# A change to a kernel

A Trainium2 kernel in raw Bass for eight cores. Each change is traced through the code before it is run; then its result is given, and at the end why.

## The inputs

From the reference program:

~~~python
D_MODEL = 1024
BATCH = 1
SEQ = 512
DEPTH = 1
CHUNK = 64
Q_BLOCK = 128
HEAD_DIM = 64
N_HEADS_FOX = D_MODEL // (2 * HEAD_DIM)
N_HEADS_DIFF = D_MODEL // (2 * HEAD_DIM)
FOX_WIDTH = N_HEADS_FOX * HEAD_DIM
DIFF_WIDTH = N_HEADS_DIFF * HEAD_DIM
MIX_WIDTH = FOX_WIDTH + DIFF_WIDTH
DIFF_HALF = HEAD_DIM // 2
IN_PROJ_WIDTH = 3 * FOX_WIDTH + N_HEADS_FOX + 3 * DIFF_WIDTH
REL_BUCKETS = 32
REL_MAX_DIST = 128
PLE_DIM = 256
PEER_HEADS = 8
PEER_N_KEYS = 128
PEER_N_EXPERTS = PEER_N_KEYS * PEER_N_KEYS
PEER_KEY_DIM = 256
PEER_TOPK = 16
PEER_TOKEN_BLOCK = 128
EPS = 1e-6
NEG_INF = -1e30
kernel_name = "fox_diffattn_peer_hybrid_layer"
_drawn_inputs = setup_inputs
def setup_inputs(seed: int = 0) -> dict:
    key = jax.random.key(seed)
    ks = jax.random.split(key, 32)
    nrm = lambda k, shape, scale: jax.random.normal(k, shape, jnp.float32) * scale
    gain = lambda k, shape: 1.0 + 0.1 * jax.random.normal(k, shape, jnp.float32)
    return {
        "x": nrm(ks[0], (BATCH, SEQ, D_MODEL), 1.0),
        "p": nrm(ks[1], (DEPTH, BATCH, SEQ, PLE_DIM), 1.0),
        "mix_norm": gain(ks[2], (DEPTH, D_MODEL)),
        "w_in": nrm(ks[3], (DEPTH, D_MODEL, IN_PROJ_WIDTH), D_MODEL ** -0.5),
        "b_f": 3.0 + 0.5 * jax.random.normal(ks[4], (DEPTH, N_HEADS_FOX), jnp.float32),
        "fox_q_gain": gain(ks[5], (DEPTH, HEAD_DIM)),
        "fox_k_gain": gain(ks[6], (DEPTH, HEAD_DIM)),
        "diff_q_gain": gain(ks[7], (DEPTH, DIFF_HALF)),
        "diff_k_gain": gain(ks[8], (DEPTH, DIFF_HALF)),
        "lambda_q1": nrm(ks[9], (DEPTH, DIFF_HALF), 0.1),
        "lambda_k1": nrm(ks[10], (DEPTH, DIFF_HALF), 0.1),
        "lambda_q2": nrm(ks[11], (DEPTH, DIFF_HALF), 0.1),
        "lambda_k2": nrm(ks[12], (DEPTH, DIFF_HALF), 0.1),
        "diff_sub_gain": gain(ks[13], (DEPTH, HEAD_DIM)),
        "rel_bias_table": nrm(ks[14], (REL_BUCKETS, N_HEADS_DIFF), 0.5),
        "w_out": nrm(ks[15], (DEPTH, MIX_WIDTH, D_MODEL), MIX_WIDTH ** -0.5),
        "peer_norm": gain(ks[16], (DEPTH, D_MODEL)),
        "peer_w_query": nrm(ks[17], (DEPTH, D_MODEL, PEER_HEADS * PEER_KEY_DIM), D_MODEL ** -0.5),
        "peer_sub_keys": nrm(ks[18], (DEPTH, PEER_HEADS, 2, PEER_N_KEYS, PEER_KEY_DIM // 2),
                             (PEER_KEY_DIM // 2) ** -0.5),
        "peer_expert_in": nrm(ks[19], (DEPTH, PEER_N_EXPERTS, D_MODEL), D_MODEL ** -0.5),
        "peer_expert_out": nrm(ks[20], (DEPTH, PEER_N_EXPERTS, D_MODEL), 0.5),
        "ple_norm": gain(ks[21], (DEPTH, D_MODEL)),
        "ple_w_gate": nrm(ks[22], (DEPTH, D_MODEL, D_MODEL), D_MODEL ** -0.5),
        "ple_w_proj": nrm(ks[23], (DEPTH, PLE_DIM, D_MODEL), PLE_DIM ** -0.5),
    }
def setup_inputs(seed=0):
    import zlib
    import numpy as np
    out = dict(_drawn_inputs(seed))
    spreads = {}
    factors = {'lambda_q2': 3.573, 'ple_norm': 3.442}
    for name, (base, spread) in spreads.items():
        noise = np.random.default_rng([zlib.crc32(name.encode()), seed]).standard_normal(out[name].shape)
        drawn = base * np.exp(spread * noise) if base else spread * noise
        out[name] = __import__('jax').numpy.asarray(drawn.astype(out[name].dtype))
    for name, factor in factors.items():
        out[name] = (out[name] * factor).astype(out[name].dtype)
    return out
~~~

## The kernel

This version passes the check below. Parts that the changes do not touch are left out, as marked.

~~~python
from contextlib import ExitStack
import numpy as np
import concourse.bass as bass
from concourse import mybir
ALU = mybir.AluOpType
ACT = mybir.ActivationFunctionType
AX_X = mybir.AxisListType.X
F32 = mybir.dt.float32
F32R = mybir.dt.float32r
U32 = mybir.dt.uint32
CORES = 8
P = 128
SEQ = 512
D = 1024
OWN = SEQ // CORES
# ... lines 16 to 21 left out
TILES = SEQ // P
CHUNKS = D // P
HEAD = 64
HALF = HEAD // 2
HEADS = 8
PAIRS = HEADS // 2
# ... lines 28 to 30 left out
NEAR = MAX_DIST + OWN
# ... lines 32 to 39 left out
STEPS = HEADS // 2
ROUNDS = HEADS // QUARTERS
QUERY_BYTES = CHUNKS * 4 * KEY_DIM * 4
# ... lines 43 to 51 left out
UNITS = TILES + 2 * PAIRS + TILES
K_UNIT = TILES
VD_UNIT = TILES + 2 * PAIRS
BLOCKS = 16
K_BLOCK, VD_BLOCK = 4, 12
RAW_RING, SPLIT_RING = 3, 5
DVE_BLOCKS = (0, 1, 2, 3)
P_RING = 4
LOW_AT = 32
IDENT, MEAN64, MEAN32, SAME, IDENT2, IOTA, TURN = 0, 128, 256, 384, 512, 576, 592
CONST_COLS = 720
def slot(b):
    return (b - BLOCKS) % SPLIT_RING - 1 if (b - BLOCKS) % SPLIT_RING else SPLIT_RING - 1
def layer(nc, x_t, x, x_own_t, x_own, consts, own_masks, rows8, cols, peer_rows, lambdas, b_f, bucket_hot, rel_table,
          w_blocks, w_forget, w_q, w_out, w_query, sub_keys, experts, w_gate, w_proj, p_t, out,
          rel_flat):
    with ExitStack() as whole:
        def sem(name):
            return whole.enter_context(nc.semaphore(name))
        at = [(nc.sbuf_base + 31) // 32 * 32]
        def sb(name, shape, dtype=F32):
            size = int(np.prod(shape[1:])) * 4
            t = nc.alloc_sbuf_tensor_at(name, shape, dtype, offset=at[0])
            at[0] += (size + 31) // 32 * 32
            assert at[0] <= nc.sbuf_usable_end, (name, at[0] - nc.sbuf_usable_end)
            return t
        def sb_at(name, shape, offset, end, dtype=F32):
            size = int(np.prod(shape[1:])) * 4
            assert offset + size <= end, (name, offset + size - end)
            return nc.alloc_sbuf_tensor_at(name, shape, dtype, offset=offset)
# ... lines 82 to 88 stand in the diff
        col = sb("col", [P, 24])
        QF_G, KF_G, QD_G, KD_G, SUB_G = 0, 1, 2, 3, 4
        OWN_G = (8, 16)
        small = sb("small", [P, 76])
# ... lines 93 to 96 left out
        eps, sign = small[:, 64:65], small[:, 65:66]
# ... lines 98 to 100 left out
        inv = sb("inv", [P, 12])
        early_at = at[0]
        w_query0 = sb("w_query0", [P, CHUNKS, 2, 2 * KEY_DIM])
        early_end = at[0]
# ... lines 105 to 111 stand in the diff
        x_dup1 = sb_at("x_dup1", [P, D], sk_at, at[0])
        c_rows = sb_at("c_rows", [P, SEQ], sk_at, at[0], F32R)
        hot_raw = sb_at("hot_raw", [LOW_AT + HEADS, PAIRS * P], early_at + 7 * SEQ * 4, early_end)
        e_rows = sb_at("e_rows", [P, SEQ], early_at + 7 * SEQ * 4, early_end, F32R)
        head_hot = sb_at("head_hot", [P, PAIRS, P], sk_at + SEQ * 4, at[0], F32R)
        own_c = sb_at("own_c", [HEADS, 2, OWN], sk_at + 2 * SEQ * 4, at[0])
        rel_sb = sb_at("rel_sb", [P, REL_COLS // P, HEADS], sk_at + 2 * SEQ * 4 + P * 4, at[0])
        own_forward = sb_at("own_forward", [P, HEADS], sk_at + 2 * SEQ * 4 + P * 8, at[0])
        late_at = at[0]
        nT_hi = sb("nT_hi", [P, CHUNKS, SEQ], F32R)
        nT_lo = sb("nT_lo", [P, CHUNKS, SEQ], F32R)
# ... lines 123 to 126 left out
        near_bias = sb("near_bias", [P, NEAR, HEADS])
# ... lines 128 to 130 left out
        w_f_parts = sb_at("w_f_parts", [P, CHUNKS, P], w_p_at, at[0], F32R)
        gate_at = at[0]
        f_mask = sb("f_mask", [P, SEQ])
        q_hot = sb("q_hot", [P, 2 * PAIRS, P])
        kT = sb("kT", [P, 2, SEQ])
        k_sq_at = at[0]
        k_sq = sb("k_sq", [P, SEQ])
        k_lo = sb_at("k_lo", [P, SEQ], k_sq_at, at[0], F32R)
        k_hi = sb("k_hi", [P, SEQ], F32R)
        mean_hi = sb("mean_hi", [P, 2, P], F32R)
        k_ri = sb("k_ri", [P, SEQ])
# ... lines 142 to 144 left out
        v_sb = sb("v_sb", [P, TILES, FOX_WIDTH])
        p_at = at[0]
        p_sb = sb("p_sb", [P, P_RING, SEQ])
        lam_tmp = sb_at("lam_tmp", [P, 64], p_at, at[0])
        lam_row = sb_at("lam_row", [P, 4 * HALF], p_at + 256, at[0])
        w_f = sb_at("w_f", [P, CHUNKS, HEADS], p_at + 1024, at[0])
        bf = sb_at("bf", [HEADS, 1], p_at + 2048, at[0])
        hot = sb_at("hot", [BUCKETS, REL_COLS], p_at + 2080, at[0])
        table = sb_at("table", [BUCKETS, HEADS], p_at + 2080 + REL_COLS * 4, at[0])
        mean_diag = sb_at("mean_diag", [P, TILES, P], p_at + 3 * SEQ * 4, at[0])
        pT_at = at[0]
        pT = sb("pT", [P, PAIRS, TILES, P])
        q_sq = sb_at("q_sq", [P, 512], pT_at + 2048, at[0])
# ... lines 158 to 164 stand in the diff
        x_raw = sb("x_raw", [P, CHUNKS, X_AT + SEQ])
        x_sb = sb("x_sb", [P, TILES, D])
        wq_sb = sb_at("wq_sb", [P, CHUNKS, D], wide_at, at[0])
        w_o = sb_at("w_o", [P, CHUNKS, D], wide_at, at[0])
        end = at[0]
        at[0] = late_at
        w_query_late = sb("w_query_late", [P, STEPS - 2, CHUNKS, 2, 2 * KEY_DIM])
        turned_ring = sb_at("turned_ring", [P, 2 * (STEPS - 2), 2 * D], late_at, at[0])
        w_g_late = sb("w_g_late", [P, CHUNKS - EARLY_GATES, D])
# ... lines 174 to 181 left out
        w_query1 = sb("w_query1", [P, CHUNKS, 2, 2 * KEY_DIM])
        query_ring = sb_at("query_ring", [P, 2, 2 * D], at[0] - QUERY_BYTES, at[0])
        w_query_of = [w_query0, w_query1] + [w_query_late[:, k] for k in range(STEPS - 2)]
        w_g_first = sb_at("w_g_first", [P, D], bias_at, w_p_at)
# ... lines 186 to 221 left out
        small_in, x_in = sem("small_in"), [sem(f"x_in{i}") for i in range(TILES)]
# ... lines 223 to 225 left out
        wquery_in = [sem(f"wquery_in{k}") for k in range(STEPS)]
        sk_in, own_in, wg_in, ple_in = sem("sk_in"), sem("own_in"), sem("wg_in"), sem("ple_in")
        mask_in, late_in = sem("mask_in"), sem("late_in")
        rel_moved, bias_ready = sem("rel_moved"), sem("bias_ready")
        filled, eps_ready = sem("filled"), sem("eps_ready")
        ones_ready = sem("ones_ready")
        x_sq, x_mean, x_ln, x_ri, own_ri = sem("x_sq"), sem("x_mean"), sem("x_ln"), sem("x_ri"), sem("own_ri")
        own_ps = sem("own_ps")
# ... lines 234 to 240 stand in the diff
        f_done, f_step, c_ready, c_moved = sem("f_done"), sem("f_step"), sem("c_ready"), sem("c_moved")
        f_low = sem("f_low")
        rel_ps, rel_out = sem("rel_ps"), sem("rel_out")
        lam_step, lam_exp, scaled = sem("lam_step"), sem("lam_exp"), sem("scaled")
        proj_done, v_out = sem("proj_done"), sem("v_out")
        q_sums = sem("q_sums")
        q_ps, q_step, q_rt, q_turned, q_ready = sem("q_ps"), sem("q_step"), sem("q_rt"), sem("q_turned"), sem("q_ready")
        k_squared, k_mean, k_ln, k_inv, k_ready = (sem("k_squared"), sem("k_mean"), sem("k_ln"), sem("k_inv"),
# ... lines 249 to 251 left out
        s_done, s_far, s_max, s_neg, s_shift = sem("s_done"), sem("s_far"), sem("s_max"), sem("s_neg"), sem("s_shift")
        p_ready, t_inv, diag_ready = sem("p_ready"), sem("t_inv"), sem("diag_ready")
        pT_done, pT_ready, o_done, o_out = sem("pT_done"), sem("pT_ready"), sem("o_done"), sem("o_out")
# ... lines 255 to 269 left out
        gate_ps, gated, lifted, added, stored = sem("gate_ps"), sem("gated"), sem("lifted"), sem("added"), sem("stored")
        OUT_BANKS, MS_BANKS, TURN_BANKS, DUP_BANK, QY_BANKS = (6, 1), (7, 5), (2, 3), 3, (4, 5)
        QYT_BANK, Y_BANKS, GATE_BANKS, PLE_BANK = 6, (7, 4), (0, 1), 6
        S_BANKS, PT_BANK, PROJ_BANK, MEAN_BANK, O_BANK = (0, 1), 2, 4, 6, 7
# ... lines 274 to 282 stand in the diff
        TURNED_ORDER = (0, 2, 4, 6, 1, 3, 5, 7)
        PICKS_FROM = (0, 1, 8) + tuple(range(TOPK, PICKS, TOPK))
        COPY_AT = (14, 18)
        CHOOSE_AT = (10, 24)
# ... lines 287 to 291 left out
        def low_made(engine, b):
            if b in DVE_BLOCKS:
                engine.wait_ge(dve_lo_made, b + 2)
            else:
                engine.wait_ge(lo_made, b - K_BLOCK + 1)
        def slot_free(engine, b):
            if b < K_BLOCK - 1:
                engine.wait_ge(vf_part, b + 1)
            else:
                engine.wait_ge(proj_done, TILES if b < K_BLOCK else K_UNIT + b - K_BLOCK + 1)
        def quarter(r):
            return slice(r * GROUP, (r + 1) * GROUP)
        def columns(r):
            return slice(r * QUARTER_D, (r + 1) * QUARTER_D)
# ... lines 306 to 313 left out
        with nc.Block("layer") as block:
            @block.sync
            def _(sp):
                def load_block(b):
                    if b >= RAW_RING:
                        low_made(sp, b - RAW_RING)
                    sp.dma_start(w_raw[:, b % RAW_RING, :], w_blocks[b]).then_inc(raw_in[b % RAW_RING], 16)
# ... lines 321 to 327 left out
                def load_first_query(first, last):
                    sp.dma_start(w_query0[:, first:last].rearrange("p c s n -> p (c s n)"),
                                 w_query[0][:, first * 4 * KEY_DIM:last * 4 * KEY_DIM]).then_inc(wquery_in[0], 16)
                def load_keys(rnd):
                    half = ROUNDS * QUARTERS * KEYS
                    sp.dma_start(sk[:, rnd].rearrange("p s c n -> p (s c n)"),
                                 sub_keys[:, rnd * half:(rnd + 1) * half]).then_inc(sk_in, 16)
                def load_out_weights(k):
                    sp.dma_start(w_o[:, 2 * k:2 * k + 2, :],
                                 w_out.rearrange("(c p) n -> p c n", p=P)[:, 2 * k:2 * k + 2, :]).then_inc(wo_in[k], 16)
# ... lines 338 to 343 left out
                load_block(1)
# ... lines 345 to 347 left out
                load_block(2)
                load_turned(4, 6, 8)
                load_block(3)
                sp.dma_start(con[:], consts).then_inc(con_in, 16)
                sp.dma_start(fz[:, 5, :], rows8[:, 0:SEQ]).then_inc(small_in, 16)
                sp.dma_start(bf[:], b_f).then_inc(small_in, 16)
                for i in range(TILES):
# ... lines 355 to 357 left out
                for at_row in (0, LOW_AT):
                    sp.dma_start(hot_raw[at_row:at_row + HEADS, :], rows8[:, SEQ:]).then_inc(small_in, 16)
                load_block(K_BLOCK)
# ... lines 361 to 364 left out
                sp.wait_ge(n_lo, CHUNKS)
                sp.wait_ge(n_own_ready, 1)
                for k in range(2):
                    load_query_weights(k)
                load_block(K_BLOCK + 1)
                sp.wait_ge(x_sq, TILES)
# ... lines 371 to 390 stand in the diff
                    if b == K_BLOCK + 8:
                        sp.dma_start(w_p[:], w_proj.rearrange("(c p) n -> p c n", p=P)).then_inc(ple_in, 16)
# ... lines 393 to 410 stand in the diff
                sp.wait_ge(proj_done, UNITS)
                for k in range(2, STEPS):
                    sp.dma_start(w_query_late[:, k - 2].rearrange("p c s n -> p (c s n)"),
                                 w_query[k]).then_inc(wquery_in[k], 16)
# ... lines 415 to 420 left out
            def _(pool):
# ... lines 422 to 424 left out
                nc.gpsimd.memset(q_hot[:], 0.0).then_inc(filled, 1)
                nc.gpsimd.memset(sign[0:OWN], 1.0).then_inc(filled, 1)
# ... lines 427 to 441 left out
                low_part(K_BLOCK)
                pool.wait_ge(con_in, 16)
                nc.gpsimd.tensor_copy(mean_hi[:].rearrange("p m q -> p (m q)"),
                                      con[:, MEAN64:MEAN32 + P]).then_inc(hot_ready, 1)
# ... lines 446 to 448 left out
                pool.wait_ge(hot_ready, 2)
                nc.gpsimd.memset(e_rows[:].bitcast(F32), 0.0).then_inc(e_zero, 1)
                low_part(K_BLOCK + 1)
# ... lines 452 to 462 stand in the diff
                        low_part(b)
                pool.wait_ge(h_ps, 2)
                for j in range(PICKS):
# ... lines 466 to 469 left out
                    elif j >= FIRST_RING:
# ... lines 471 to 482 left out
            def _(pe):
# ... lines 484 to 488 left out
                def value_chunk(c):
                    b, s = c // 2, slice(c % 2 * 512, (c % 2 + 1) * 512)
# ... lines 491 to 496 left out
                    if c < CHUNKS - 1:
                        for i in range(TILES):
                            product(i, nT_hi, hi, c == 0, False)
                        pe.wait_ge(n_lo, c + 1)
                        for i in range(TILES):
# ... lines 502 to 522 left out
                def turn_means():
                    pe.wait_ge(ones_ready, 1)
                    pe.wait_ge(mean_turn, TILES)
# ... lines 526 to 529 left out
                def wide_chunk(u, c):
# ... lines 531 to 542 left out
                    pe.wait_ge(lo_made, b - K_BLOCK + 1)
# ... lines 544 to 549 left out
                    else:
                        i = u % TILES
# ... lines 552 to 557 left out
                def narrow(bank, width, chunks, weight, stationary, n_chunks=CHUNKS, first=0):
                    for c in chunks:
                        for half in range(2):
                            t = nc.tensor.matmul(banks[half * OWN:(half + 1) * OWN, bank, 0:width], stationary(c),
                                                 weight(c, half), start=(c == first), stop=(c == n_chunks - 1))
                    return t
                def key_means(n):
# ... lines 565 to 574 left out
                    nc.tensor.matmul(banks[:, MEAN_BANK, :], mean, k_lo[:], start=False, stop=True).then_inc(k_mean, 1)
                def pair_scores(n):
                    if n < PAIRS:
# ... lines 578 to 581 left out
                        if n == 0:
                            pe.wait_ge(hot_ready, 2)
                            pe.wait_ge(c_moved, 5)
                            pe.wait_ge(q_ready, 6)
                        nc.tensor.matmul(banks[:, S_BANKS[n % 2], :], q_hot[:, n, :], keys, start=True, stop=False)
                        nc.tensor.matmul(banks[:, S_BANKS[n % 2], :], head_hot[:, n, :], c_rows[:], start=False, stop=True).then_inc(s_done, 1)
                        return
                    pe.wait_ge(s_max, score_of(n))
# ... lines 590 to 617 stand in the diff
                    at_col = n * OWN
                    for i in tiles:
                        for g in range(2):
                            s = slice(g * OWN, (g + 1) * OWN)
                            t = nc.tensor.matmul(banks[s, O_BANK, at_col:at_col + OWN],
                                                 v_sb[:, i, m * P + g * HEAD:m * P + (g + 1) * HEAD], pT[:, m, i, s],
                                                 start=(first and i == 0), stop=(i == TILES - 1), skip_group_check=True)
                    if last:
                        t.then_inc(o_done, 1)
                def fox_values(n):
                    pe.wait_ge(pT_ready, n + 1)
                    pe.wait_ge(v_out, TILES)
                    if n == 0:
                        pe.wait_ge(q_ready, 6)
                    times_values(n, range(TILES), True, True)
                def diff_values(i):
                    pe.wait_ge(pT_ready, 2 * PAIRS)
                    pe.wait_ge(v_out, TILES + i + 1)
                    if i == 0:
                        pe.wait_ge(o_out, 1)
                    for n in range(PAIRS, 2 * PAIRS):
                        times_values(n, [i], n == PAIRS, i == TILES - 1 and n == 2 * PAIRS - 1)
                def queries():
# ... lines 641 to 646 left out
                    t.then_inc(q_ps, 1)
                def turn_queries():
# ... lines 649 to 651 left out
                    for j in range(PAIRS):
                        t = nc.tensor.transpose(banks[:, QT_BANK, j * P:(j + 1) * P], q_tok[:, j * P:(j + 1) * P], ident)
# ... lines 654 to 660 left out
                def own_forget():
                    pe.wait_ge(c_ready, 4)
                    nc.tensor.matmul(banks[:, C_BANK, 0:HEADS], own_c[:].rearrange("g a t -> g (a t)"),
                                     con[0:HEADS, IDENT:IDENT + HEADS], start=True, stop=True).then_inc(c_moved, 1)
                    pe.wait_ge(c_moved, 2)
                    nc.tensor.matmul(banks[:, C_BANK, 0:HEADS], con[OWN:P, TURN:TURN + P], own_forward[OWN:P, :],
                                     start=True, stop=True).then_inc(c_moved, 1)
                def own_inverse_rms():
                    pe.wait_ge(con_in, 16)
                    pe.wait_ge(x_ri, 1)
                    nc.tensor.matmul(banks[:, REL_BANK, 0:1], con[OWN:P, TURN:TURN + P], rstd[OWN:P, TILES - 1:TILES],
                                     start=True, stop=True).then_inc(own_ps, 1)
                between = {}
                def after(u, c, step, *args):
                    between.setdefault((u, c), []).append((step, args))
                after(K_UNIT, 1, turn_means)
                after(K_UNIT, 3, own_inverse_rms)
                after(K_UNIT, 7, queries)
                after(K_UNIT, 7, key_means, 0)
                after(K_UNIT + 1, 5, own_forget)
                after(K_UNIT + 2, 1, turn_queries)
                for n in range(2 * PAIRS):
                    u = K_UNIT + n
                    if n:
                        after(u + 1, 3, key_means, n)
                    if n == 0:
                        after(u + 2, 5, pair_scores, n)
                        after(u + 3, 1, turn_weights, n)
                        after(u + 3, 6, fox_values, n)
                    elif n < PAIRS:
                        after(u + 2, 0, pair_scores, n)
                        after(u + 2, 6, turn_weights, n)
# ... lines 693 to 701 stand in the diff
                    forget_chunk(c)
                    if c == 1:
                        distances()
                for u in range(K_UNIT, UNITS):
                    for c in range(CHUNKS):
# ... lines 707 to 709 left out
                def by_quarters(bank, chunks, weight, stationary, first, last, at_col=0, width=QUARTER_D):
                    for c in chunks:
                        for r in range(QUARTERS):
                            t = nc.tensor.matmul(banks[quarter(r), bank, at_col:at_col + width], stationary(c),
                                                 weight(c, r), start=(c == first), stop=(c == last))
                    return t
                def project_out(g, chunks):
                    return by_quarters(OUT_BANKS[g], chunks, lambda c, r: w_o[:, c, columns(r)],
                                       lambda c: oT[:, c, g * GROUP:(g + 1) * GROUP], 0, CHUNKS - 1)
# ... lines 719 to 721 left out
                diff_values(TILES - 1)
# ... lines 723 to 727 left out
                nc.tensor.matmul(banks[:, PROJ_BANK, 0:PAIRS * OWN], con[:, MEAN64:MEAN64 + P],
# ... lines 729 to 735 left out
                def own_mean(k):
                    pe.wait_ge(m_sq, k + 1)
                    nc.tensor.matmul(banks[:, MS_BANKS[k // GROUPS], k:k + 1], con[:, SAME:SAME + P],
                                     own_ssq[:, k:k + 1], start=True, stop=True).then_inc(m_ps, 1)
                def turn_own(k):
                    if k == GROUPS:
                        pe.wait_ge(dup_out, 4)
                    for j in range(2):
                        pe.wait_ge(h_ready, 2 * k + j + 1)
                        if k:
                            pe.wait_ge(own_T, 2 * k + j - 1)
                        nc.tensor.transpose(banks[:, TURN_BANKS[j], 0:P], h[:, k % GROUPS, j * P:(j + 1) * P],
                                            ident).then_inc(own_turned, 1)
                def own_chunk(g, c):
# ... lines 750 to 756 stand in the diff
                    for j in range(2):
                        pe.wait_ge(own_T, 2 * g + j + 1)
                        t = by_quarters(QY_BANKS[k % 2], range(j, CHUNKS, 2),
                                        lambda c, r: w_query_of[2 * rnd + r // 2][:, c, r % 2, :],
                                        lambda c: own_chunk(g, c), 0, CHUNKS - 1)
                    t.then_inc(qy_ps, 1)
                def turn_query(k):
# ... lines 764 to 766 left out
                    for c in range(2):
                        t = nc.tensor.transpose(banks[:, QYT_BANK, c * P:(c + 1) * P],
                                                q_own[:, k % 2, c * P:(c + 1) * P], ident)
                    t.then_inc(qy_turned, 1)
                def query_scores(k):
# ... lines 772 to 775 left out
                    elif k == 1:
                        pe.wait_ge(h_ready, 4)
                    for c in range(2):
                        for r in range(QUARTERS):
                            t = nc.tensor.matmul(banks[quarter(r), S_BANKS[k % 2], c * KEYS:(c + 1) * KEYS],
# ... lines 781 to 783 left out
                def copy_tokens(g, half):
# ... lines 785 to 789 left out
                    for part in range(2):
# ... lines 791 to 793 left out
                        nc.tensor.matmul(banks[:, DUP_BANK, part * QUARTER_D:(part + 1) * QUARTER_D],
                                         con[quarter(r), SAME:SAME + P], n_sb[quarter(r), g, :], start=True,
# ... lines 796 to 863 left out
            def _(act):
# ... lines 865 to 921 left out
                def key_squares(n):
                    act.wait_ge(proj_done, K_UNIT + n + 1)
                    if n:
                        act.wait_ge(k_mean, n)
                    for squares in (k_sq, k_hi):
                        nc.scalar.activation(squares[:], banks[:, PROJ_BANK + n % 2, :], ACT.Square).then_inc(k_squared, 1)
                def key_inverse(n):
                    act.wait_ge(k_mean, n + 1)
# ... lines 930 to 934 left out
                def key_high_rows(n):
                    act.wait_ge(k_ready, n + 1)
                    if n > PAIRS:
                        act.wait_ge(s_done, score_of(n))
                    for g in range(2):
                        s = slice(g * HEAD, (g + 1) * HEAD)
                        nc.scalar.copy(k_parts[s, g, :], kT[s, n % 2, :]).then_inc(k_high_rows, 1)
# ... lines 942 to 962 left out
                act.wait_ge(o_done, PAIRS + 1)
# ... lines 964 to 979 left out
                def query_out(k):
# ... lines 981 to 994 left out
                    nc.scalar.copy(scores[:, k].rearrange("p c n -> p (c n)"),
                                   banks[:, S_BANKS[k % 2], 0:2 * KEYS]).then_inc(sc_out, 1)
# ... lines 997 to 1046 left out
            def _(dve):
# ... lines 1048 to 1052 left out
                def value_out(t, u):
                    dve.wait_ge(proj_done, u + 1)
                    if t == 0:
                        dve.wait_ge(x_ri, 1)
                    if t >= TILES:
                        dve.wait_ge(o_done, PAIRS)
                    bank = PROJ_BANK + u % 2 if t >= TILES else VF_BANKS[t]
                    nc.vector.tensor_scalar(v_sb[:, t % TILES, :], banks[:, bank, :], rstd[:, t % TILES:t % TILES + 1],
                                            None, ALU.mult).then_inc(v_out, 1)
# ... lines 1062 to 1091 left out
                dve.wait_ge(x_sq, TILES)
                nc.vector.tensor_scalar(mean_eps, ssq, 1.0 / D, EPS, ALU.mult, ALU.add).then_inc(x_mean, 1)
# ... lines 1094 to 1103 left out
                dve.wait_ge(e_zero, 1)
# ... lines 1105 to 1113 left out
                nc.vector.tensor_tensor(fz[:, 0, :], banks[0:HEADS, F_BANK, :], fz[:, 3, :], ALU.add).then_inc(f_step, 1)
# ... lines 1115 to 1119 left out
                nc.vector.tensor_scalar(fz[:, 3, :], fz[:, 0, :], bf[:, 0:1], 0.0, ALU.add, ALU.min).then_inc(f_step, 1)
                nc.vector.tensor_scalar(col[:, QF_G:QF_G + 1], col[:, QF_G:QF_G + 1], col[:, KF_G:KF_G + 1],
                                        HEAD ** -0.5, ALU.mult, ALU.mult).then_inc(scaled, 1)
# ... lines 1123 to 1130 left out
                for j in range(2):
                    nc.vector.tensor_reduce(lam[:, j:j + 1], lam_tmp[:, 32 * j:32 * j + 32], AX_X,
                                            ALU.add).then_inc(lam_step, 1)
# ... lines 1134 to 1140 left out
                nc.vector.tensor_tensor_scan(fz[:, 2, :], fz[:, 0, :], fz[:, 3, :], 0.0, ALU.mult,
                                             ALU.add).then_inc(f_step, 1)
# ... lines 1143 to 1149 left out
                for half in range(2):
                    nc.vector.tensor_copy(own_c[:, half, :], fz[:, 2, OWN_AT:SEQ]).then_inc(c_ready, 1)
                dve.wait_ge(c_moved, 1)
                nc.vector.tensor_copy(own_forward[:], banks[:, C_BANK, 0:HEADS]).then_inc(c_moved, 1)
                dve.wait_ge(c_moved, 3)
                for half in range(2):
                    s = slice(half * OWN, (half + 1) * OWN)
                    nc.vector.tensor_copy(c_col[s, :], banks[s, C_BANK, half:HEADS:2]).then_inc(c_moved, 1)
                dve.wait_ge(q_ps, 1)
# ... lines 1159 to 1163 left out
                nc.vector.tensor_reduce(q_ms[0:OWN, 0, 0:8], q_sq[0:OWN].rearrange("p (g d) -> p g d", d=HEAD), AX_X,
                                        ALU.add).then_inc(q_sums, 1)
                nc.vector.tensor_reduce(q_ms[OWN:P, 0, :], q_sq[OWN:P].rearrange("p (g d) -> p g d", d=HALF), AX_X,
                                        ALU.add).then_inc(q_sums, 1)
                dve.wait_ge(q_sums, 2)
                nc.vector.tensor_scalar(q_ms[0:OWN, 1, :].rearrange("p (g a) -> p g a", a=2),
                                        q_ms[0:OWN, 0, 0:8].unsqueeze(2).to_broadcast([OWN, 8, 2]), 1.0 / HEAD, None,
# ... lines 1171 to 1178 left out
                def sign_of_tiles():
# ... lines 1180 to 1182 left out
                    nc.vector.tensor_scalar(sign[OWN:P], lam[OWN:P, 4:5], -LAMBDA_INIT, None,
                                            ALU.add).then_inc(lam_step, 1)
                def spread_queries():
# ... lines 1186 to 1189 left out
                    for g in range(2):
                        s = slice(g * HEAD, (g + 1) * HEAD)
                        nc.vector.tensor_scalar(q_hot[s, 0:PAIRS, g * OWN:(g + 1) * OWN], turned_q[s, :, 0:OWN],
                                                col[s, QF_G:QF_G + 1], None, ALU.mult).then_inc(q_ready, 1)
                    for r in range(4):
                        s, m = slice(r * HALF, (r + 1) * HALF), r % 2
                        nc.vector.tensor_scalar(q_hot[s, PAIRS:, m * OWN:(m + 1) * OWN], turned_q[s, :, OWN:P],
                                                col[s, QD_G:QD_G + 1], None, ALU.mult).then_inc(q_ready, 1)
                def key_norm(n):
                    dve.wait_ge(k_inv, n + 1)
                    if 2 <= n < PAIRS + 2:
                        dve.wait_ge(s_done, n - 1)
                    nc.vector.tensor_tensor(kT[:, n % 2, :], banks[:, PROJ_BANK + n % 2, :], k_ri[:],
                                            ALU.mult).then_inc(k_ready, 1)
                def split_queries(part):
                    dve.wait_ge(q_ready, 6)
                    for g in range(2) if part == 0 else ():
                        s = slice(g * HEAD, (g + 1) * HEAD)
                        nc.vector.tensor_copy(q_high[s, g], q_hot[s, PAIRS:, :]).then_inc(q_parts, 1)
                    if part:
# ... lines 1210 to 1216 stand in the diff
                    for g in range(2):
                        s, other = slice(g * HEAD, (g + 1) * HEAD), slice((1 - g) * HEAD, (2 - g) * HEAD)
                        dve.wait_ge(k_high_rows, 2 * (n - PAIRS) + g + 1)
                        nc.vector.tensor_tensor(k_parts[other, g, :], kT[s, n % 2, :], k_parts[s, g, :].bitcast(F32),
                                                ALU.subtract).then_inc(k_low_rows, 1)
                def score_max(n, g):
                    s = score_of(n, g)
# ... lines 1224 to 1230 stand in the diff
                        dve.wait_ge(bias_ready, n - PAIRS + 1)
                    if not fox_pair:
                        near = near_bias[:, :, 2 * (n - PAIRS) + g]
                        farthest = far_top[:, s % P_RING:s % P_RING + 1]
                        nc.vector.tensor_tensor_reduce(out=p_sb[:, s % P_RING, 0:FAR], in0=banks[:, S_BANKS[g], 0:FAR],
                                                       in1=d_mask[:, 0:FAR], scale=1.0, scalar=LOWEST, op0=ALU.add,
                                                       op1=ALU.max, accum_out=farthest).then_inc(s_far, 1)
                        nc.vector.tensor_tensor_reduce(out=p_sb[:, s % P_RING, FAR:], in0=banks[:, S_BANKS[g], FAR:],
                                                       in1=near, scale=1.0, scalar=LOWEST, op0=ALU.add,
# ... lines 1240 to 1245 left out
                    nc.vector.tensor_tensor_reduce(out=p_sb[:, s % P_RING, :], in0=banks[:, S_BANKS[n % 2], :],
                                                   in1=f_mask[:], scale=1.0, scalar=LOWEST, op0=ALU.add, op1=ALU.max,
                                                   accum_out=top[:, s:s + 1]).then_inc(s_max, 1)
                    dve.wait_ge(s_max, s + 1)
                    nc.vector.tensor_scalar(shift0[:, n:n + 1], top[:, s:s + 1], c_col[:, n:n + 1], -1.0, ALU.add,
                                            ALU.mult).then_inc(s_neg, 1)
                    dve.wait_ge(s_neg, n + 1)
                    nc.vector.tensor_tensor(shift[:, s:s + 1], shift0[:, n:n + 1], c_col[:, n:n + 1],
                                            ALU.add).then_inc(s_shift, 1)
                def weight_diag(n, g):
# ... lines 1256 to 1258 left out
                    dve.wait_ge(p_ready, s + 1)
                    nc.vector.reciprocal(inv[:, s:s + 1], total[:, s:s + 1]).then_inc(t_inv, 1)
                    dve.wait_ge(t_inv, s + 1)
                    if n < PAIRS:
# ... lines 1263 to 1278 stand in the diff
                                          banks[:, O_BANK, 0:PAIRS * OWN]).then_inc(o_out, 1)
                def pair_weights(n):
                    for g in range(tiles_of(n)):
                        score_max(n, g)
                    for g in range(tiles_of(n)):
                        weight_diag(n, g)
# ... lines 1285 to 1288 left out
                key_norm(1)
                pair_weights(0)
                weights_out(0)
                split_queries(0)
# ... lines 1293 to 1310 stand in the diff
                nc.vector.scalar_tensor_tensor(out=oT[:, PAIRS:, :].rearrange("p n t -> p (n t)"),
                                               in0=banks[:, O_BANK, PAIRS * OWN:], scalar=col[:, SUB_G:SUB_G + 1],
                                               in1=o_sq[:].rearrange("p n t -> p (n t)"), op0=ALU.mult,
                                               op1=ALU.mult).then_inc(sub_done, 1)
                def lift(k, bank):
                    for j in range(2):
                        half = h[:, k % GROUPS, j * P:(j + 1) * P]
                        nc.vector.tensor_tensor(half, half, banks[:, bank, j * P:(j + 1) * P],
                                                ALU.add).then_inc(h_ready, 1)
# ... lines 1320 to 1340 left out
                def choose(k):
# ... lines 1342 to 1346 left out
                    def each(op, after=(0, 0)):
                        done = []
                        for c in range(2):
                            if after[c]:
                                dve.wait_ge(top_step, after[c])
# ... lines 1352 to 1354 left out
                    def decode(first, last, side):
# ... lines 1356 to 1372 left out
                        nc.vector.scalar_tensor_tensor(out=idx[:, k * TOPK + first:k * TOPK + last], in0=key[:, 0, 0:n],
                                                       scalar=float(KEYS), in1=key[:, 1, 0:n], op0=ALU.mult,
                                                       op1=ALU.add).then_inc(idx_ready, 1)
                        if k == STEPS - 1:
                            dve.wait_ge(idx_ready, STEPS + 2)
                            for part in range(2):
                                nc.vector.tensor_scalar(idx_parts[:, part:part + 1], idx[:, PICKS - 1:], 2, part,
                                                        ALU.mult, ALU.add).then_inc(idx_ready, 1)
# ... lines 1381 to 1458 left out
                def embedded(g):
# ... lines 1460 to 1463 left out
                    nc.vector.tensor_tensor(res[:, g], gate[:, g], h[:, g], ALU.add).then_inc(added, 1)
# ... lines 1465 to 1513 left out
def kernel(x, p, mix_norm, w_in, b_f, fox_q_gain, fox_k_gain, diff_q_gain, diff_k_gain, lambda_q1,
# ... lines 1515 to 1561 left out
    for core in range(CORES):
# ... lines 1563 to 1565 left out
        arrays = dict(shared, x=rolled, x_t=np.concatenate([gains, rolled.T], axis=1).reshape(CHUNKS, P, X_AT + SEQ),
                      x_own_t=tokens[own][::-1].T.reshape(CHUNKS, P, OWN).transpose(1, 0, 2).reshape(P, -1),
                      x_own=by_quarters(tokens[own][::-1]),
                      own_masks=masks, rows8=rows, p_t=embeds[own][::-1].T)
        in_maps.append({f"in_{name}": np.ascontiguousarray(arrays[name]) for name in _PARTS})
    nc = bacc.Bacc("TRN2", target_bir_lowering=False, num_devices=CORES)
    args = [nc.dram_tensor(f"in_{name}", in_maps[0][f"in_{name}"].shape, F32, kind="ExternalInput").ap()
            for name in _PARTS]
    args.append(nc.dram_tensor("out", (P, HALF_D), F32, kind="ExternalOutput").ap())
    args.append(nc.dram_tensor("rel_flat", (REL_COLS, HEADS), F32).ap())
# ... lines 1576 to 1580 left out
~~~

## The check

Each version is built for the chip and then run in the instruction-level simulator with its race detector on. The run must end, and the outputs must be finite and agree with the reference within bounds. A version can fail by a data race, a semaphore race, a deadlock, NaN or inf, wrong values, a read of memory that it has not written, or a refusal by the build. The simulator fills memory that was never written with NaN and refuses most reads of bytes that still belong to an earlier tile.

## Change 1, to the kernel above

~~~diff
--- before.py
+++ after.py
@@ -82,7 +82,6 @@
         banks = whole.enter_context(nc.psum_tensor("banks", [P, 8, 512], F32))
         con = sb("con", [P, CONST_COLS])
         ident = con[:, IDENT:IDENT + P]
-        ident2 = con[:, IDENT2:IDENT2 + OWN]
         ident4 = con[:, SAME:SAME + GROUP]
         h = sb("h", [P, GROUPS, QUARTER_D])
         peer_row = sb("peer_row", [P, QUARTER_D])
@@ -105,7 +104,7 @@
         fz = sb_at("fz", [HEADS, 6, SEQ], early_at, early_end)
         k_parts = sb_at("k_parts", [P, 2, SEQ], early_at, early_end, F32R)
         q_high = sb_at("q_high", [P, 2, PAIRS, P], early_at + 2 * SEQ * 4, early_end, F32R)
-        q_low = sb_at("q_low", [P, PAIRS, P], early_at + 4 * SEQ * 4, early_end, F32R)
+        q_low = sb_at("q_low", [P, 2, PAIRS, P], early_at + 4 * SEQ * 4, early_end, F32R)
         d_mask = sb_at("d_mask", [P, SEQ], early_at + 6 * SEQ * 4, early_end)
         sk_at = at[0]
         sk = sb("sk", [P, ROUNDS, QUARTERS, 2, KEYS])
@@ -158,7 +157,6 @@
         q_tok = sb_at("q_tok", [P, 512], pT_at + 4096, at[0])
         n_own = sb_at("n_own", [P, CHUNKS, OWN], pT_at + 6144, at[0])
         q_ms = sb_at("q_ms", [P, 4, 16], pT_at, at[0])
-        diag = sb("diag", [P, 2, OWN])
         oT = sb("oT", [P, 2 * PAIRS, OWN])
         o_sq = sb_at("o_sq", [P, PAIRS, OWN], pT_at, at[0])
         wide_at = at[0]
@@ -234,7 +232,7 @@
         mean_turn, mean_rows, row_ri, eps_rows = sem("mean_turn"), sem("mean_rows"), sem("row_ri"), sem("eps_rows")
         n_hi, n_lo, n_own_ready = sem("n_hi"), sem("n_lo"), sem("n_own_ready")
         vf_part, f_abs, warmed = sem("vf_part"), sem("f_abs"), sem("warmed")
-        e_zero = sem("e_zero")
+        e_zero, q_zero, d_in = sem("e_zero"), sem("q_zero"), sem("d_in")
         wf_hi, wf_lo = sem("wf_hi"), sem("wf_lo")
         hi_made, lo_made = sem("hi_made"), sem("lo_made")
         dve_lo_made = sem("dve_lo_made")
@@ -274,9 +272,9 @@
         F_BANK, Q_BANK, C_BANK, QT_BANK = 0, 1, 0, 7
         VF_BANKS, ROW_BANK, REL_BANK = (4, 5, 2, 3), 7, 1
         BLOCKS_BESIDE = {0: (6, 7), 1: (8,), 2: (9,), 3: (10,), 4: (11,), 5: (12, 13), 6: (14, 15)}
-        EARLY_CHUNK = 5
         WARM_UP = 12
-        SCORE_AT, TURN_AT = 4, 1
+        SCORE_AT, TURN_AT = 3, 7
+        BIAS_AT = 3
         LIFT_GROUP, TURN_GROUP, MEAN_GROUP = 2, 3, 4
         EMBED_BEFORE = (PICKS - 7, PICKS - 6)
         GATES_BEFORE = range(PICKS - 5, PICKS - 1)
@@ -371,20 +369,22 @@
                 for k in range(2, 4):
                     load_query_weights(k)
                 load_block(K_BLOCK + 2)
+                load_block(K_BLOCK + 3)
                 sp.dma_start(f_mask[:], own_masks[0]).then_inc(mask_in, 16)
-                sp.dma_start(d_mask[:], own_masks[1]).then_inc(mask_in, 16)
+                load_block(K_BLOCK + 4)
+                sp.wait_ge(q_ps, 1)
+                load_block(K_BLOCK + 5)
                 sp.wait_ge(rel_moved, 16)
                 for half in range(2):
                     windows = bass.AP(rel_flat.tensor, 0, [[HEADS, OWN], [1, NEAR * HEADS]])
                     sp.dma_start(near_bias[half * OWN:(half + 1) * OWN].rearrange("p n g -> p (n g)"),
                                  windows).then_inc(rel_moved, 16)
-                load_block(K_BLOCK + 3)
-                load_block(K_BLOCK + 4)
+                sp.dma_start(d_mask[:], own_masks[1]).then_inc(d_in, 16)
+                load_out_weights(0)
                 for r in range(QUARTERS):
                     sp.dma_start(peer_row[quarter(r)], peer_rows[r].partition_broadcast(GROUP)).then_inc(late_in, 16)
                 sp.dma_start(h[:].rearrange("p g n -> p (g n)"), x_own).then_inc(late_in, 16)
-                sp.wait_ge(q_ps, 1)
-                for b in range(K_BLOCK + 5, BLOCKS):
+                for b in range(K_BLOCK + 6, BLOCKS):
                     load_block(b)
                     if b < K_BLOCK + 9:
                         load_out_weights(b - K_BLOCK - 5)
@@ -393,18 +393,16 @@
                         sp.dma_start(p_sbT[:], p_t.rearrange("(c p) n -> p c n", p=P)).then_inc(ple_in, 16)
                         sp.wait_ge(c_moved, 5)
                         load_keys(1)
-                        load_first_query(EARLY_CHUNK, EARLY_CHUNK + 1)
-                sp.wait_ge(s_done, PAIRS)
-                load_keys(0)
                 low_made(sp, BLOCKS - 1)
                 sp.dma_start(w_query1[:, first_chunks:].rearrange("p c s n -> p (c s n)"),
                              w_query[1][:, first_chunks * 4 * KEY_DIM:]).then_inc(wquery_in[1], 16)
+                sp.wait_ge(k_mean, 2 * PAIRS)
+                load_keys(0)
                 sp.wait_ge(proj_done, VD_UNIT)
                 sp.dma_start(w_query1[:, 0:first_chunks].rearrange("p c s n -> p (c s n)"),
                              w_query[1][:, 0:first_chunks * 4 * KEY_DIM]).then_inc(wquery_in[1], 16)
                 sp.wait_ge(s_max, 3 * PAIRS)
-                load_first_query(0, EARLY_CHUNK)
-                load_first_query(EARLY_CHUNK + 1, CHUNKS)
+                load_first_query(0, CHUNKS)
                 gates = w_gate.rearrange("(c p) n -> p c n", p=P)
                 sp.dma_start(w_g_first[:], gates[:, 0, :]).then_inc(wg_in, 16)
                 sp.dma_start(w_g_early[:], gates[:, 1:EARLY_GATES, :]).then_inc(wg_in, 16)
@@ -452,11 +450,15 @@
                 for n in range(2 * PAIRS):
                     pool.wait_ge(k_squared, 2 * n + 2)
                     nc.gpsimd.tensor_tensor(k_lo[:], k_sq[:], k_hi[:].bitcast(F32), ALU.subtract).then_inc(k_low, 1)
-                    if 1 <= n <= PAIRS:
-                        if n == 1:
+                    if n == 1:
+                        pool.wait_ge(c_moved, 5)
+                        nc.gpsimd.memset(q_low[:].bitcast(F32), 0.0).then_inc(q_zero, 1)
+                    if BIAS_AT <= n < BIAS_AT + PAIRS:
+                        if n == BIAS_AT:
                             pool.wait_ge(rel_moved, 48)
-                            pool.wait_ge(mask_in, 32)
-                        heads = near_bias[:, :, 2 * n - 2:2 * n]
+                            pool.wait_ge(d_in, 16)
+                        m = n - BIAS_AT
+                        heads = near_bias[:, :, 2 * m:2 * m + 2]
                         nc.gpsimd.tensor_tensor(heads, heads, d_mask[:, FAR:].unsqueeze(2).to_broadcast([P, NEAR, 2]),
                                                 ALU.add).then_inc(bias_ready, 1)
                     for b in BLOCKS_BESIDE.get(n, ()):
@@ -590,28 +592,25 @@
                     pe.wait_ge(q_parts, 6)
                     m = n - PAIRS
                     for g in range(2):
-                        s = slice(g * HEAD, (g + 1) * HEAD)
                         pe.wait_ge(k_low_rows, 2 * m + g + 1)
                         nc.tensor.matmul(banks[:, S_BANKS[g], :], q_high[:, g, m, :], k_parts[:, g, :], start=True,
                                          stop=False)
-                        nc.tensor.matmul(banks[:, S_BANKS[g], :], q_low[s, m, :], k_parts[s, g, :], start=False,
+                        nc.tensor.matmul(banks[:, S_BANKS[g], :], q_low[:, g, m, :], k_parts[:, g, :], start=False,
                                          stop=True).then_inc(s_done, 1)
                 def turn_weights(n):
-                    if n >= 2:
+                    if n >= PAIRS:
+                        pe.wait_ge(pT_ready, n)
+                    elif n >= 2:
                         pe.wait_ge(pT_ready, n - 1)
                     else:
                         pe.wait_ge(v_out, TILES)
                     for g in range(tiles_of(n)):
                         s = score_of(n, g)
+                        bank = PT_BANK + (n % 2 if n < PAIRS else g)
                         pe.wait_ge(diag_ready, s + 1)
                         for i in range(TILES):
-                            weights_of = p_sb[:, s % P_RING, i * P:(i + 1) * P]
-                            if n < PAIRS:
-                                t = nc.tensor.transpose(banks[:, PT_BANK + n % 2, i * P:(i + 1) * P], weights_of, ident)
-                            else:
-                                out_at = i * P + g * OWN
-                                t = nc.tensor.matmul(banks[:, PT_BANK + n % 2, out_at:out_at + OWN], weights_of,
-                                                     diag[:, s % 2, :], start=True, stop=True)
+                            t = nc.tensor.transpose(banks[:, bank, i * P:(i + 1) * P], p_sb[:, s % P_RING, i * P:(i + 1) * P],
+                                                    ident)
                         t.then_inc(pT_done, 1)
                 def times_values(n, tiles, first, last):
                     m = n % PAIRS
@@ -693,9 +692,9 @@
                         after(u + 3, 0, fox_values, n)
                     else:
                         after(u + 2, SCORE_AT, pair_scores, n)
-                        after(u + 3, TURN_AT, turn_weights, n)
-                after(VD_UNIT + 2, 5, diff_values, 0)
-                after(VD_UNIT + 3, 0, diff_values, 1)
+                        after(u + 2, TURN_AT, turn_weights, n)
+                after(VD_UNIT + 2, 0, diff_values, 0)
+                after(VD_UNIT + 2, 6, diff_values, 1)
                 after(VD_UNIT + 3, 5, diff_values, 2)
                 for c in range(CHUNKS):
                     value_chunk(c)
@@ -750,7 +749,7 @@
                     return n2T[:, g, c % 2, quarter(c // 2)]
                 def query_step(k):
                     g, rnd = k // ROUNDS, k % ROUNDS
-                    pe.wait_ge(wquery_in[2 * rnd], 16 if rnd else 48)
+                    pe.wait_ge(wquery_in[2 * rnd], 16)
                     pe.wait_ge(wquery_in[2 * rnd + 1], 16 if rnd else 32)
                     if k >= 2:
                         pe.wait_ge(qy_out, k - 1)
@@ -1210,7 +1209,8 @@
                         g = part - 1
                         s, other = slice(g * HEAD, (g + 1) * HEAD), slice((1 - g) * HEAD, (2 - g) * HEAD)
                         dve.wait_ge(q_parts, 2)
-                        nc.vector.tensor_tensor(q_low[s], q_hot[s, PAIRS:, :], q_high[s, g].bitcast(F32),
+                        dve.wait_ge(q_zero, 1)
+                        nc.vector.tensor_tensor(q_low[s, g], q_hot[s, PAIRS:, :], q_high[s, g].bitcast(F32),
                                                 ALU.subtract).then_inc(q_parts, 1)
                         nc.vector.tensor_copy(q_high[other, g], q_high[s, g].bitcast(F32)).then_inc(q_parts, 1)
                 def key_low_rows(n):
@@ -1224,7 +1224,7 @@
                     fox_pair = n < PAIRS
                     dve.wait_ge(s_done, s + 1)
                     if s == 0:
-                        dve.wait_ge(mask_in, 32)
+                        dve.wait_ge(mask_in, 16)
                     if s >= P_RING:
                         dve.wait_ge(pT_done, s - P_RING + 1)
                     if not fox_pair and g == 0:
@@ -1263,16 +1263,19 @@
                         nc.vector.tensor_scalar(p_sb[:, s % P_RING, :], p_sb[:, s % P_RING, :], inv[:, s:s + 1], None,
                                                 ALU.mult).then_inc(diag_ready, 1)
                         return
-                    if s >= PAIRS + 2:
-                        dve.wait_ge(pT_done, s - 1)
-                    nc.vector.tensor_scalar(diag[:, s % 2, :], ident2, inv[:, s:s + 1], sign[:], ALU.mult,
-                                            ALU.mult).then_inc(diag_ready, 1)
+                    nc.vector.tensor_scalar(p_sb[:, s % P_RING, :], p_sb[:, s % P_RING, :], inv[:, s:s + 1], sign[:],
+                                            ALU.mult, ALU.mult).then_inc(diag_ready, 1)
                 def weights_out(n):
                     dve.wait_ge(pT_done, score_of(n, tiles_of(n) - 1) + 1)
-                    if n >= PAIRS:
-                        dve.wait_ge(o_done, n - PAIRS + 1)
-                    nc.vector.tensor_copy(pT[:, n % PAIRS].rearrange("p i t -> p (i t)"),
-                                          banks[:, PT_BANK + n % 2, :]).then_inc(pT_ready, 1)
+                    if n < PAIRS:
+                        nc.vector.tensor_copy(pT[:, n].rearrange("p i t -> p (i t)"),
+                                              banks[:, PT_BANK + n % 2, :]).then_inc(pT_ready, 1)
+                        return
+                    dve.wait_ge(o_done, n - PAIRS + 1)
+                    for g in range(2):
+                        turned = banks[:, PT_BANK + g, :].rearrange("p (i a t) -> p i t a", a=2, t=OWN)
+                        t = nc.vector.tensor_reduce(pT[:, n - PAIRS, :, g * OWN:(g + 1) * OWN], turned, AX_X, ALU.add)
+                    t.then_inc(pT_ready, 1)
                 def fox_out():
                     dve.wait_ge(o_done, PAIRS)
                     nc.vector.tensor_copy(oT[:, 0:PAIRS, :].rearrange("p n t -> p (n t)"),
@@ -1293,18 +1296,17 @@
                 for n in range(2, 2 * PAIRS):
                     pair_weights(n - 1)
                     key_norm(n)
-                    if n >= PAIRS:
-                        key_low_rows(n)
                     weights_out(n - 1)
                     if n < PAIRS:
                         split_queries(n - 1)
                     if n == PAIRS + 1:
                         fox_out()
+                    if n >= PAIRS:
+                        key_low_rows(n)
+                pair_weights(2 * PAIRS - 1)
                 value_out(TILES, VD_UNIT)
-                pair_weights(2 * PAIRS - 1)
-                value_out(TILES + 1, VD_UNIT + 1)
                 weights_out(2 * PAIRS - 1)
-                for t in range(2, TILES):
+                for t in range(1, TILES):
                     value_out(TILES + t, VD_UNIT + t)
                 dve.wait_ge(sub_ri, 1)
                 dve.wait_ge(scaled, 3)
~~~

### Trace

1. The hunks in order.
- `ident2` is dropped.
- `q_low` grows to [P,2,PAIRS,P].
- `diag` is dropped, so later buffers sit 512 bytes lower.
- Semaphores `q_zero` and `d_in` are new.
- `EARLY_CHUNK` goes, `SCORE_AT, TURN_AT` become 3, 7, and `BIAS_AT` is 3.
- The sync queue reorders blocks, masks and `near_bias`. The `q_ps` wait comes earlier, and `load_keys(0)` now waits on `k_mean`. The first query load is one DMA.
- Pool zeroes `q_low` at n=1 and adds the bias at n=3..6.
- PE runs the low product over 128 rows and turns both diff tiles by transposes into banks 2 and 3. `turn_weights` and `diff_values` move.
- `wquery_in[0]` waits for 16.
- DVE scales `p_sb` in place and reduces two halves into `pT`. `key_low_rows` and the closing order move.

2. `q_low` space. Its size is 2\*4\*128\*4 = 4096 bytes at offset 8192, so it ends at 12288, exactly where `d_mask` starts (6\*2048). It covers rows 4 and 5 of `fz`. Formerly chunk 5 of `w_query0` (bytes 10240..12288) was loaded early; that DMA is removed, as it must be. `load_first_query(0, CHUNKS)` is one DMA, matching the wait for 16. It follows `s_max` 12, and 4+8 = 12 scores exist, so every read of `q_low`, `q_high`, `k_parts` and `d_mask` is over.

3. Does the memset overrun live `fz` rows? Pool waits `c_moved` 5. The earlier sync queue loaded over row 5 after that same count. PE reads `c_rows` after `pe.wait_ge(c_moved, 5)`, so the forget computation that uses `fz` appears finished by then. The readers of row 4 are partly left out, but the DVE writes shown (`own_c`, `c_col`) come after the scan. Nothing printed contradicts it.

4. Could Pool stall for ever at `c_moved` 5? At n=1 it has passed `k_squared` 4, which needs `proj_done` 6, i.e. unit 5 finished. `own_forget` stands at (K_UNIT+1, 5), inside unit 5. Its second matmul gives count 3, and DVE then adds 4 and 5 with no other wait. It moves on.

5. Low product. `q_low[s, g]` holds the low part on 64 partitions, the other 64 hold zeros, and the subtraction waits `q_zero` 1. PE waits `q_parts` 6, which is 2+2+2 from parts 0, 1 and 2. The rows of `k_parts[:, g, :]` that meet zeros hold finite low key rows, written before `k_low_rows` 2m+g+1. The sum equals the former half-height product.

6. Sync queue. Blocks 7 and 8 need lows of 4 and 5, both made before Pool's loop. `q_ps` comes from `queries` at (4,7), which needs block 4 and the query weights already issued. Block 9 needs low(6), made beside n=0. `load_out_weights(0)` lands on `wq_sb` after `q_ps`. The loop gives b=10, 11, 12 indices 1, 2, 3, so four loads remain. Block 10 needs low(7), also beside n=0. Pool at n=3 waits `rel_moved` 48 and `d_in`, whose DMAs are issued before sync needs any low made at n=3 or later. There is no cycle.

7. Masks. DVE's s=0 reads only `f_mask`, for which `mask_in` 16 is the whole count. Diff scores read `d_mask` after `bias_ready`, and Pool passed `d_in` before raising it. The bias for m is made at Pool n=m+3, while `score_max(4+m, 0)` needs `bias_ready` m+1; n=6 serves pair 7. Pool n=6 needs `k_squared` 14, hence unit 10, which precedes pair 7.

8. `load_keys(0)` overwrites `c_rows` and `head_hot`, last read by `pair_scores(3)` at (9,0). `k_mean` 8 comes from `key_means(7)` at (12,3). The Trainium skill (TensorE) says matmuls complete in program order, so those reads are over. `key_norm(5)`, which waits `s_done` 4, also lies ahead of key 7. The wait sits before `proj_done` 12 and needs nothing that sync still owes.

9. PE order for pair 4. `pair_scores(4)` is at (10,3), now ahead of `key_means(5)` in that list. It needs `k_low_rows` 1 and 2. DVE iteration 4 does `pair_weights(3)`, `key_norm(4)`, `weights_out(3)`, `key_low_rows(4)`. `turn_weights(3)` is at (9,6) and `key_means(4)` at (9,3), both earlier. Could ACT hold `key_high_rows(4)` behind `key_inverse(5)`? That would be a cycle, since `key_inverse(5)` needs `k_mean` 6. The ACT loop is left out, so this stays open.

10. `turn_weights(4)` at (10,7) needs `pT_ready` 4 and `diag_ready` 5 and 6. If ACT does `key_squares(6)` first, that needs `proj_done` 11, i.e. unit 10, whose last chunk is c=7; the steps are hung after it. No new PE increment lay between (10,7) and the former (11,1), so moving up costs no producer. Iteration 5 needs `fox_values(3)` at (10,0) for `fox_out`, before `pair_scores(5)` at (11,3).

11. The end. `key_norm(7)` needs `key_means(7)` at (12,3), and `weights_out(6)` needs the turn at (12,7). `pair_scores(7)` is at (13,3) and its turn at (13,7). DVE then does `pair_weights(7)`, `value_out(4, 12)`, `weights_out(7)`. If unit 14 reuses bank 4 it needs `v_out` 5, which precedes `weights_out(7)`. `diff_values(0)` at (14,0) gets `pT_ready` 8 and `v_out` 5. `diff_values(1)` at (14,6) needs `v_out` 6, from unit 13. `diff_values(2)` at (15,5) needs unit 14. All are supplied.

12. Values of the turn. Columns of `q_hot` 0:64 and 64:128 are the two half-softmaxes, and `sign` carries 1 and the negative lambda by partition. Scaling `p_sb` by `inv` and `sign`, transposing, then viewing `(i a t) -> p i t a` and adding over a=2 gives [P,4,64], the shape of `pT[:, m, :, g*64:(g+1)*64]`. The former product with `diag` summed the same pair. The reduce reads one PSUM tensor and writes SBUF, which is legal. Both pointer scalars are fp32 in SBUF from partition 0.

13. Banks and rings. For n=4 the wait on `pT_ready` 4 clears both bank 2 and bank 3; each later n waits for all earlier reductions. `score_max` at s=8 waits `pT_done` 5 before reusing slot 0, and s=11 waits 8. `pT` reuse waits `o_done` n-3. The old `diag` ring wait goes with `diag`.

14. Only the second reduce increments `pT_ready`. Is the first ordered with PE? The Trainium skill (PSUM) calls VectorE's queue strict FIFO and says that engine-attached updates fire on completion, so the second finishing follows the first. Strict FIFO is about queue order, so a detector demanding an increment per write would object; this is a small remaining risk.

15. The 512-byte shift moves `oT` and `wide_at` against late buffers anchored at `late_at`. `w_query1` and `first_chunks` are placed in lines left out, so the overlap cannot be formed.

16. Weighing. No certain fault was met. The riskiest new access is the pair of transposes into banks 2 and 3, closed by `pe.wait_ge(pT_ready, n)`. Next is the `q_low` zeroing, closed by `dve.wait_ge(q_zero, 1)`. What stays open is ACT's unseen order, the shifted layout and the single increment for two reduces. The forecast is a pass.

Verdict before the run: it passes the check (chance of passing: 77 in 100).

### Result

The version passed the check. It also gave the right result on a Trainium2 chip.

## Why change 1 passed

A near version deadlocked:

~~~text
DeadlockException: Deadlock detected!
simulate(): machine quiescent with 17 timeline(s) still parked — deadlock:
  core 0 I-1503: parked on SemWait { wait: SyncWait { sync_type: semaphore, id: 126, ant_name: Some("wquery_in0"), wait_mode: sem_ge_imm, wait_value: Some(64), wait_reg: None }, receive_overhead_ns: 12 }
  core 0 I-2410: parked on SemWait { wait: SyncWait { sync_type: semaphore, id: 221, ant_name: Some("qy_ps"), wait_mode: sem_ge_imm, wait_value: Some(1), wait_reg: None }, receive_overhead_ns: 4 }
[cut]
~~~

From that version to this one:

~~~diff
--- before.py
+++ after.py
@@ -750,5 +750,5 @@
                 def query_step(k):
                     g, rnd = k // ROUNDS, k % ROUNDS
-                    pe.wait_ge(wquery_in[2 * rnd], 16 if rnd else 64)
+                    pe.wait_ge(wquery_in[2 * rnd], 16)
                     pe.wait_ge(wquery_in[2 * rnd + 1], 16 if rnd else 32)
                     if k >= 2:
~~~

The easiest place to break was the count on `wquery_in[0]`. The kernel before this change loads `w_query0` in three parts: chunk 5 early, then 0 to 4, then 6 and 7. Each adds 16, so `query_step` waits for 48.

The new `q_low` covers bytes 8192 to 12288 of that area, including chunk 5. The early load therefore has to go, and one `load_first_query(0, CHUNKS)` remains. Its `.then_inc(wquery_in[0], 16)` can bring the semaphore only to 16, and `pe.wait_ge(wquery_in[2 * rnd], 16)` asks for exactly that in round 0.

The near version differs only in asking for 64. Its message shows I-1503 parked on `wquery_in0` with `wait_value: Some(64)`. I-2410 is parked on `qy_ps` at 1, likely a consumer of the product that `query_step` signals only after its waits.

The rule comes from the code and is confirmed by the message: a `wait_ge` above the sum of all increments is never met. `wquery_in[1]` still receives two loads, and its wait for 32 fits.

The single load is also late enough. It stands after `sp.wait_ge(s_max, 3 * PAIRS)`, when all 12 scores are done, among them the 8 that use `q_low`, `q_high` and `k_parts`.

The trace in hindsight. Step 2 decided it: one DMA, "matching the wait for 16", placed after `s_max` 12. 

Steps 3, 9, 10 and 15 rested partly on left-out lines: the readers of `fz` row 4, the ACT order, the place where hung steps run, and the late layout. The simulator pass settles these for the check. It shows that ACT's order closes no cycle and that the detector accepts the single increment after two reductions in step 14. The separate chip run gave the right result, but one such run does not prove every ordering.

Step 16 ranked the transposes and the `q_low` zeroing as riskiest and left out the load count, although step 2 had closed it.

To carry over. When a change merges or splits the DMAs that feed one semaphore, add up every increment it can receive and compare the sum with each wait on it. Check too that the merged load follows the last use of the bytes it overwrites.
